# A change to a kernel

A Trainium2 kernel in raw Bass. Each change is traced through the code before it is run; then its result is given, and at the end why.

## The inputs

From the reference program:

~~~python
D_MODEL = 1024
BATCH = 1
SEQ = 256
DEPTH = 2
SSD_HEADS = 16
SSD_HEAD_DIM = 64
SSD_WIDTH = SSD_HEADS * SSD_HEAD_DIM
SSD_GROUPS = 4
SSD_STATE = 128
CONV_K = 4
SSD_CHUNK = 128
CONV_DIM = SSD_WIDTH + 2 * SSD_GROUPS * SSD_STATE
ATT_HEADS = 16
ATT_HEAD_DIM = 64
ATT_WIDTH = ATT_HEADS * ATT_HEAD_DIM
ATT_BRANCHES = ((128, 1), (512, 4), (2048, 16))
BAND_BLOCK = 128
MIX_WIDTH = SSD_WIDTH + ATT_WIDTH
IN_PROJ = SSD_WIDTH + CONV_DIM + SSD_HEADS + 3 * ATT_WIDTH
D_FF = 2816
EPS = 1e-6
DEPTH_2 = 1
CONV_DIM_2 = 512
CONV_WIDTH = 31
GLA_HEADS = 4
GLA_DK = 128
GLA_DV = 256
GLA_LOWRANK = 16
GLA_TAU = 16.0
GLA_CHUNK = 64
QK_DIM = GLA_HEADS * GLA_DK
V_DIM = GLA_HEADS * GLA_DV
N_BRANCH = 2
N_GROUPS = 4
EXPERTS_PER_GROUP = 8
N_EXPERTS = N_GROUPS * EXPERTS_PER_GROUP
TOP_K = 2
D_EXPERT = 512
N_MOD = 6
IN_SIZES = (2 * CONV_DIM_2, QK_DIM, QK_DIM, V_DIM, V_DIM, GLA_LOWRANK, N_BRANCH * D_MODEL)
_drawn_inputs = setup_inputs
def setup_inputs(seed=0):
    out = dict(first_inputs(seed))
    for name, value in second_inputs(seed + 1).items():
        if name != "x":
            out[name + "_2"] = value
    return out
def setup_inputs(seed=0):
    import zlib
    import numpy as np
    out = dict(_drawn_inputs(seed))
    spreads = {}
    factors = {'ffn1_norm': 3.5,
     'd_skip': 5.963,
     'ssd_norm': 3.205,
     'q_norm': 8.0,
     'k_norm': 8.0,
     'ffn2_norm': 5.293,
     'b_ada_2': 4.612,
     'g_norm1_2': 6.376,
     'b_dw_2': 64.0,
     'g_conv_ln_2': 64.0,
     'b_conv_ln_2': 200.0,
     'b_conv_pw_2': 157.92,
     'w_a2_2': 3.524,
     'b_a2_2': 34.582,
     'g_gla_norm_2': 8.0,
     'g_norm2_2': 5.044,
     'b_router_g_2': 22.965,
     'b_router_e_2': 80.078}
    for name, (base, spread) in spreads.items():
        noise = np.random.default_rng([zlib.crc32(name.encode()), seed]).standard_normal(out[name].shape)
        drawn = base * np.exp(spread * noise) if base else spread * noise
        out[name] = __import__('jax').numpy.asarray(drawn.astype(out[name].dtype))
    for name, factor in factors.items():
        out[name] = (out[name] * factor).astype(out[name].dtype)
    return out
~~~

## The kernel

This version passes the check below. Parts that the changes do not touch are left out, as marked.

~~~python
import itertools
from contextlib import ExitStack
import concourse.bass as bass
from concourse import mybir
import numpy as np
F32 = mybir.dt.float32
F32R = mybir.dt.float32r
U32 = mybir.dt.uint32
ALU = mybir.AluOpType
ACT = mybir.ActivationFunctionType
AX_X = mybir.AxisListType.X
P = 128
SEQ = 256
NT = SEQ // P
D = 1024
KD = D // P
DEPTH = 2
D_FF = 2816
NF = D_FF // P
EPS = 1e-6
# ... lines 21 to 27 left out
BLK = 256
# ... lines 29 to 32 left out
SLOTS = 4
SLOT = KD * BLK
SLOT_D = D
LOAD = 16
C_FFN1, C_MIX, C_FFN2, C_CW, C_CB, C_SSD, C_QN, C_KN = 0, 8, 16, 24, 88, 104, 112, 113
N_COLA = 114
CW2 = 512
NC2 = CW2 // P
CONV_W = 31
# ... lines 42 to 53 left out
CAP = 64
# ... lines 55 to 97 left out
def two_blocks(nc, d, out):
    fills = []
    slots, rows_d = [], []
    for l in range(DEPTH):
# ... lines 102 to 107 left out
        for j in range(8):
            fills += [(("qk", l, j), 1), (("bc", l, j), 1)]
        fills += [(("v", l, 0), 1), (("v", l, 1), 1), (("state", l), 2), (("v", l, 2), 1), (("off", l), 2),
                  (("v", l, 3), 1), (("qkt", l), 8), (("yt", l), 4), (("att", l), 2 * HEADS + 4),
                  (("norm", 3 * l + 2), 4), (("mod", 4 * l + 2), 1), (("ffn", 2 * l + 1), NF)]
        slots += [(("ffn", 2 * l), NF), (("win", l), 24), (("wout", l), 8), (("ffn", 2 * l + 1), NF)]
        rows_d += [(("ffn", 2 * l), NF), (("ffn", 2 * l + 1), NF)]
    U1 = 3 * DEPTH
    A1 = 4 * DEPTH
    fills += [(("mod", 4 * DEPTH - 1), 1), (("norm", U1), 4), ("modt", 1), ("shift", 1), ("a1", 1), (("qk2", 0), 1), ("a2", 2)]
    fills += [(("qk2", j), 1) for j in range(1, 4)]
# ... lines 119 to 125 stand in the diff
    slots += [("win2", N_PROJ2), ("pw", 2), ("glao", 4), ("wout2", 4), ("moe", EXPERTS * CPE)]
    rows_d += [("moe", EXPERTS * CPE)]
    BLOCKS = ("xbc", "z", "qk", "v", "qk2", "v2", "pc", "r", "gates", "ygla", "pwb")
    FILL, RING, ROWD = Order(fills), Order(slots), Order(rows_d)
    AF = attention_fills()
    ctx = ExitStack()
    with ctx:
        def sb(name, shape, dt=F32):
            return ctx.enter_context(nc.sbuf_tensor(name, shape, dt))
        def sem(name):
            return ctx.enter_context(nc.semaphore(name))
# ... lines 137 to 142 stand in the diff
        low_at = [0]
        def beside(to):
            if to > low_at[0]:
# ... lines 146 to 154 left out
        ue = over("ue", [KD, 2, 2 * CAP])
# ... lines 156 to 166 left out
        xnT = sb("xnT", [P, KD, SEQ])
# ... lines 168 to 184 left out
        at = [0]
# ... lines 186 to 198 left out
        xsc = part([NT, D])
# ... lines 200 to 202 left out
        after = at[0]
        at[0] = here
        xtok = part([NT, D])
        xdt = part([NT, D])
        at[0] = max(after, at[0])
        here = at[0]
        xc = part([NX, SEQ])
        after = at[0]
        at[0] = here
        xdec = part([D])
        prev = part([GROUPS, BLK])
        at[0] = after
# ... lines 215 to 235 left out
        ada = part([D])
        assert at[0] <= ARENA, at[0]
        at[0] = 2 * 2 * SEQ + NT * D
# ... lines 239 to 245 stand in the diff
        graw = part([GH, SEQ])
        bcum = part([GH, SEQ])
        here = at[0]
        lev_e = part([2, GH * SEQ])
        lev_qk = part([2, GH * SEQ])
        at[0] = here
        merged = part([KD, SEQ])
        at[0] = here + 4 * GH * SEQ
# ... lines 254 to 259 stand in the diff
        zsq = part([NC2, SEQ])
        mean = part([SEQ])
# ... lines 262 to 268 stand in the diff
        at[0] = here + 4 * GH * SEQ + 2 * GH * P + GH * P + KD * SEQ
        y2 = part([NT, D])
        rowf = part([3, D])
        assert at[0] <= ARENA, at[0]
        at[0] = A_X + 2 * KD * SEQ
# ... lines 274 to 282 left out
        at[0] = A_X
# ... lines 284 to 288 left out
        at[0] = A_OUT
# ... lines 290 to 315 left out
        loaded = [sem(f"loaded{s}") for s in range(SLOTS)]
        loaded_d = [sem(f"loaded_d{s}") for s in range(SLOTS)]
        freed_d = [sem(f"freed_d{s}") for s in range(SLOTS)]
        freed = [sem(f"freed{s}") for s in range(SLOTS)]
        filled = sem("filled")
        drained = [sem(f"drained{b}") for b in range(4)]
# ... lines 322 to 368 left out
        z_out = sem("z_out")
        pc_in = sem("pc_in")
        var2 = sem("var2")
        std2 = sem("std2")
        zn_ready = sem("zn_ready")
        zs_ready = sem("zs_ready")
        og_ready = sem("og_ready")
# ... lines 376 to 381 stand in the diff
        u2_ready = sem("u2_ready")
        rt_in = sem("rt_in")
# ... lines 384 to 403 left out
        dve_step = sem("dve_step")
# ... lines 405 to 408 left out
        def wait_filled(eng, m):
            eng.wait_ge(filled, fill_count(m))
        def wait_slot_read(eng, n0, i=0, j=0):
            n = n0 + j
            eng.wait_ge(freed[n % SLOTS], i + (n // SLOTS + 1))
        def wait_drained(eng, m0, i=0, j=0):
            m = m0 + j
            eng.wait_ge(drained[m % 4], i + (m // 4 + 1))
        def bank_of(m):
            return misc[:, m % 4, :]
# ... lines 419 to 430 left out
        def wait_split(eng, sems, n0, i=0, j=0):
            eng.wait_ge(sems[(n0 + j) % SLOTS], i + split_count(n0 + j))
        def wait_split_d(eng, sems, n0, i=0, j=0):
            eng.wait_ge(sems[(n0 + j) % SLOTS], i + ((n0 + j) // SLOTS + 1))
        def low_part(n):
            return ring_low[:, n % SLOTS, :].rearrange("p (k f) -> p k f", k=KD)
# ... lines 437 to 446 left out
        def wait_pair(eng, half, i, x):
            n = RING["moe"] + 4 * half + x
            eng.wait_ge(loaded[n % SLOTS], i * (2 * LOAD) + LOAD * (n // SLOTS + 1))
        def wait_pair_d(eng, half, i, c):
            n = ROWD["moe"] + 4 * half + c
            eng.wait_ge(loaded_d[n % SLOTS], i * (2 * LOAD) + LOAD * (n // SLOTS + 1))
        def wait_pair_read(eng, half, i, x):
            n = RING["moe"] + 4 * half + x
            eng.wait_ge(freed[n % SLOTS], i * 2 + (n // SLOTS + 1))
# ... lines 456 to 486 left out
        def _(sp):
            def claim(n0, i, j):
                n = n0 + j
                if n >= SLOTS or not isinstance(i, int):
                    sp.wait_ge(freed[n % SLOTS], i + n // SLOTS)
# ... lines 492 to 498 left out
            def load_down(n0, i, j, down, row):
                claim_d(n0, i, j)
                s = (n0 + j) % SLOTS
                sp.dma_start(ring_d[:, s, :], down[bass.ds(row, P), :]).then_inc(loaded_d[s], LOAD)
            def load_block(n0, i, j, w, col):
                claim(n0, i, j)
                n = n0 + j
                sp.dma_start(block_part(n), w[:, bass.ds(col, BLK)].rearrange("(k p) f -> p k f", p=P))\
                    .then_inc(loaded[n % SLOTS], LOAD)
            def load_rows(n0, i, j, w, r):
                claim(n0, i, j)
                n = n0 + j
                sp.dma_start(rows_part(n), w[bass.ds(r * 2 * P, 2 * P), :].rearrange("(a p) f -> p a f", p=P))\
                    .then_inc(loaded[n % SLOTS], LOAD)
# ... lines 513 to 562 left out
            for j in range(2):
                claim(n0 + j, 0, 0)
                sp.dma_start(pw_part(n0 + j), d["w_conv_pw_2"][0][:, j * 512:(j + 1) * 512]
                             .rearrange("(k p) f -> p k f", p=P)).then_inc(loaded[(n0 + j) % SLOTS], LOAD)
# ... lines 567 to 572 left out
            def load_expert(e, x, w):
                claim(RING["moe"], e, x)
                sp.dma_start(expert_part(ring, x), w[bass.ds(e * D, D), :].rearrange("(p k) f -> p k f", p=P)
                             [:, x % 2 * KH:(x % 2 + 1) * KH, :]).then_inc(loaded[(RING["moe"] + x) % SLOTS], LOAD)
# ... lines 577 to 583 left out
        def _(pe):
            def three(dst, wh, wl, mh, ml, start, stop, **kw):
                pe.matmul(dst, wh, ml, start=start, stop=False, **kw)
                pe.matmul(dst, wl, mh, start=False, stop=False, **kw)
                return pe.matmul(dst, wh, mh, start=False, stop=stop, **kw)
            def claim_bank(m0, i=0, j=0):
                m = m0 + j
                if m >= 4 or not isinstance(i, int):
                    pe.wait_ge(drained[m % 4], i + m // 4)
                return bank_of(m)
            def wait_slot(n0, i=0, j=0):
                n = n0 + j
                pe.wait_ge(loaded[n % SLOTS], i * LOAD + LOAD * (n // SLOTS + 1))
# ... lines 597 to 619 left out
            def norm(u):
                pe.wait_ge(xsc_ready, u - U1 + 1)
                turn(FILL["norm", u], xsc, range(4))
                for q in range(4):
                    wait_drained(pe, FILL["norm", u] + q)
            def gate_up(m0, n0, i, c, u=None):
                b = claim_bank(m0, i, c)
                for g in range(2):
# ... lines 628 to 630 left out
                    cs = slice(c % 2 * P, (c % 2 + 1) * P)
                    for k in range(KD):
                        if u is not None and g == 0 and k % 2 == 0:
                            wait_drained(pe, FILL["norm", u] + k // 2)
# ... lines 635 to 637 left out
            def down(m0, n0, d0, g0, i, c, start, stop):
# ... lines 639 to 645 left out
                for t, cc in quarters:
                    ts = slice(t * P, (t + 1) * P)
                    cs = slice(cc * 512, (cc + 1) * 512)
                    mm = three(acc[:, t, cs], hidh[:, q, ts], hidl[:, q, ts], high_r[:, dn % SLOTS, cs],
                               ring_d_low[:, dn % SLOTS, cs], start, stop, skip_group_check=True)
                    if c % 2 == 0 and t == 0:
                        mm.then_inc(freed[(n0 + c + cc) % SLOTS], 1)
# ... lines 653 to 669 left out
            def cols_out(m0, n0, i, j, src=xnT, u=None):
                wait_slot(n0, i, j)
                b = claim_bank(m0, i, j)
                w = block_part(n0 + j)
                for c in range(2):
                    for k in range(KD):
                        if u is not None and c == 0 and k % 2 == 0:
                            wait_drained(pe, FILL["norm", u] + k // 2)
# ... lines 678 to 683 stand in the diff
                w = block_part(n0 + j)
                for t in range(NT):
                    for k in range(KD):
                        mm = pe.matmul(b[:, t * BLK:(t + 1) * BLK], xnT[:, k, t * P:(t + 1) * P], w[:, k, :],
                                       start=(k == 0), stop=(k == KD - 1))
                mm.then_inc(freed[(n0 + j) % SLOTS], 1)
            def project(l, m, b):
                n = RING["win", l] + 8 + b
                wait_split(pe, low_in, n)
                to = claim_bank(m)
# ... lines 694 to 698 left out
                mm.then_inc(freed[n % SLOTS], 1)
# ... lines 700 to 787 left out
            def attention_and_out(l, a):
# ... lines 789 to 833 left out
                for h in range(HEADS + 3):
# ... lines 835 to 846 left out
                    if h in UNITS:
                        mm = out_rows(UNITS[h])
                        if UNITS[h] % 2:
                            mm.then_inc(freed[(n0 + UNITS[h] // 2) % SLOTS], 1)
# ... lines 851 to 854 left out
                out_rows(15, [1]).then_inc(freed[(n0 + 7) % SLOTS], 1)
            def modulation(p):
                pe.wait_ge(ada_ready, p + 1)
                b = claim_bank(FILL["mod", p])
# ... lines 859 to 861 left out
            def w_in2():
                n0 = RING["win2"]
                b = claim_bank(FILL["a1"])
                for k in range(KD):
# ... lines 866 to 872 stand in the diff
                            b = claim_bank(FILL["a2"] + q)
                            for hh in range(2):
                                h = 2 * q + hh
                                mm = pe.matmul(b[:, hh * SEQ:(hh + 1) * SEQ], wa2[:, h * DK:(h + 1) * DK],
                                               a1T[0:RANK, :], start=True, stop=True)
# ... lines 878 to 897 stand in the diff
            def pairs(k):
                if k == len(LEVELS):
                    for j in range(4):
                        wait_drained(pe, FILL["qk2", j])
                else:
                    pe.wait_ge(lev_qk_ready, k + 1)
                for t in range(NT):
                    b = claim_bank(FILL["pairs", k] + t)
# ... lines 906 to 948 left out
            def moment(k, name, src):
                pe.wait_ge(z_out, k + 1)
# ... lines 951 to 954 left out
            def conv_branch():
                pe.wait_ge(zs_ready, 1)
                for j in range(2):
# ... lines 958 to 960 left out
                    for q in range(2):
# ... lines 962 to 967 left out
                        mm.then_inc(freed[n % SLOTS] if q else filled, 1)
                pe.wait_ge(og_ready, 1)
# ... lines 970 to 982 left out
            def w_out2():
# ... lines 984 to 993 left out
                for r in range(2):
# ... lines 995 to 999 left out
                    mm.then_inc(freed[n % SLOTS], 1)
                for c in range(2):
                    for r in range(2, 4):
# ... lines 1003 to 1007 left out
                        if c == 1:
                            mm.then_inc(freed[n % SLOTS], 1)
                        elif r == 3:
                            mm.then_inc(acc_half, 1)
            def router():
                banks = [claim_bank(FILL["router"] + t) for t in range(NT)]
                for k in range(KD):
                    if k % 2 == 0:
                        wait_drained(pe, FILL["norm", U1 + 1] + k // 2)
# ... lines 1017 to 1030 left out
            def gathered_experts():
# ... lines 1032 to 1065 left out
                def down_e(i, half, j):
                    banks = [claim3(i, j + c) for c in range(2)]
                    for c in range(CPE):
                        wait_pair_split_d(pe, low_in_d, half, i, c)
                        s = (ROWD["moe"] + c) % SLOTS
                        for cc in range(2):
                            cs = slice(cc * 512, (cc + 1) * 512)
# ... lines 1073 to 1205 left out
        def _(pool):
# ... lines 1207 to 1243 left out
            for p in range(PIECES):
# ... lines 1245 to 1259 left out
                        load((u + 2) // KD, (u + 2) % KD)
                pool.nop().then_inc(ada_ready, 1)
            pool.wait_ge(modt_ready, 1)
            pool.dma_start(rows_d2[0:PIECES * KD, :], modt[0:PIECES * KD, 0:P]).then_inc(rows_out, 16)
            pool.dma_start(rows_d2[PIECES * KD:, :], modt[0:3 * KD, P:2 * P]).then_inc(rows_out, 16)
            pool.wait_ge(rows_out, 32)
            wait_slot_read(pool, RING["pw"] + 1)
            for i, (row, dst) in enumerate(((GA1, garow), (PIECES + 1, g1row), (SH2, shrow), (GA2, rowf[:, 0, :]),
                                            (PIECES + 2, rowf[:, 1, :]), (SHF, rowf[:, 2, :]))):
                pool.dma_start(dst, rows_d2[row * KD:(row + 1) * KD, :].rearrange("k p -> (k p)").partition_broadcast(P))\
                    .then_inc(rows_in if i else garow_in, 16)
        @block.scalar
        def _(act):
# ... lines 1273 to 1286 left out
            def norm(u, gain, dst=xnT, shift=None):
# ... lines 1288 to 1291 left out
            def rows_high(u, gain):
                for q in range(4):
                    wait_filled(act, FILL["norm", u] + q)
# ... lines 1295 to 1299 left out
            def rms(u, after_it):
# ... lines 1301 to 1305 left out
                act.activation(row_rstd[:, :], acc[:, 0, 0:SEQ], ACT.Copy).then_inc(row_ready, 1)
            def high_block(n0, i, j):
                s = (n0 + j) % SLOTS
                act.wait_ge(loaded[s], i * LOAD + LOAD * ((n0 + j) // SLOTS + 1))
                act.activation(high_b[:, s, :], ring[:, s, :], ACT.Copy).then_inc(high_in[s], 1)
            def high_rows(d0, i, c):
                s = (d0 + c) % SLOTS
                act.wait_ge(loaded_d[s], i * LOAD + LOAD * ((d0 + c) // SLOTS + 1))
                act.activation(high_r[:, s, :], ring_d[:, s, :], ACT.Copy).then_inc(high_in_d[s], 1)
# ... lines 1315 to 1354 left out
            def ssd_and_projections(l):
# ... lines 1356 to 1358 left out
                for q in range(4):
                    wait_drained(act, FILL["norm", 3 * l + 1] + q)
                act.activation(xh[:, :, :], xnT[:, :, :], ACT.Copy).then_inc(xs_high, 1)
                def high_w_block(b):
# ... lines 1363 to 1365 left out
                    act.wait_ge(loaded[n % SLOTS], LOAD * (n // SLOTS + 1))
                    act.activation(high_w(b), ring[:, n % SLOTS, :], ACT.Copy).then_inc(high_in[n % SLOTS], 1)
# ... lines 1368 to 1410 left out
                for j in range(4):
# ... lines 1412 to 1417 left out
                    if j == 1:
                        for q in range(2):
                            m = FILL["state", l] + q
                            wait_filled(act, m)
                            act.activation(prev[:, 2 * q:2 * q + 2, :], bank_of(m).rearrange("p (a b) -> p a b", a=2),
                                           ACT.Copy).then_inc(drained[m % 4], 1)
# ... lines 1424 to 1432 left out
            def attention(l):
                m0 = FILL["att", l]
                scale = HD ** -0.5
                def values_turned(q):
                    m = m0 + AF["Y", q]
                    wait_filled(act, m)
                    act.activation(yT[:, KD + 2 * q:KD + 2 * q + 2, :], bank_of(m).rearrange("p (a b) -> p a b", a=2),
                                   ACT.Copy).then_inc(drained[m % 4], 1)
                for h in range(HEADS + 2):
# ... lines 1442 to 1447 left out
                    if h >= 2:
# ... lines 1449 to 1453 left out
                        act.activation(pT[:, hh % 2, :], bank_of(m)[:, 0:3 * P], ACT.Copy).then_inc(pt_ready, 1)
# ... lines 1455 to 1464 left out
            def w_in2():
                m, n0 = FILL["a1"], RING["win2"]
                wait_filled(act, m)
                act.activation(a1T[0:RANK, :], bank_of(m)[0:RANK, 0:SEQ], ACT.Copy).then_inc(drained[m % 4], 1)
                def qk2_out(j):
                    evac(FILL["qk2", j], n0 + j, q2k2[:, 2 * j:2 * j + 2, :], 2, scale=DK ** -0.5 if j < 2 else 1.0)
                def v2_out(j):
# ... lines 1472 to 1507 stand in the diff
                    if j == 6:
                        act.wait_ge(zn_ready, 1)
                        for c in range(NC2):
                            ins = act.activation(zc[:, c, :], zc[:, c, :], ACT.Silu,
# ... lines 1512 to 1514 left out
            def gathered_experts():
                def high(i, half, x):
                    n = RING["moe"] + 4 * half + x
                    s = n % SLOTS
                    wait_pair(act, half, i, x)
                    act.activation(high_b[:, s, :], ring[:, s, :], ACT.Copy).then_inc(high_in[s], 1)
                def high_d(i, half, c):
                    s = (ROWD["moe"] + c) % SLOTS
                    wait_pair_d(act, half, i, c)
                    act.activation(high_r[:, s, :], ring_d[:, s, :], ACT.Copy).then_inc(high_in_d[s], 1)
                def copy3(i, j, dst, src):
                    act.activation(dst, src, ACT.Copy).then_inc(drained[(M0 + j) % 4], 1)
# ... lines 1527 to 1544 left out
                def tokens(i, groups, turn_=0):
                    for q in groups:
                        wait_pair_filled(act, i, F_TOKENS[q] if turn_ == 0 else q - 3)
                        act.activation(ue[:, 2 * q:2 * q + 2, :, 0:CAP],
                                       bank_of(M0 + TOKENS[q])[:, 0:2 * P].rearrange("p (a b c) -> p a b c", a=2, b=2),
                                       ACT.Copy).then_inc(ue_high, 1)
# ... lines 1551 to 1609 left out
            for l in range(DEPTH):
# ... lines 1611 to 1616 left out
                if not l:
                    for i, dst in enumerate((cola[:, 0, :], cola[:, 1, :], colb[:, :], colc[:, :])):
                        m = FILL["params"] + i
                        wait_filled(act, m)
                        act.activation(dst, bank_of(m)[:, 0:dst.shape[1]], ACT.Copy).then_inc(drained[m % 4], 1)
# ... lines 1622 to 1640 left out
            act.nop().then_inc(modt_ready, 1)
# ... lines 1642 to 1644 left out
            act.wait_ge(var_ready, U1 + 2)
# ... lines 1646 to 1648 left out
            for x_ in range(4):
                n = RING["moe"] + x_
                act.wait_ge(loaded[n % SLOTS], LOAD * (n // SLOTS + 1))
                act.activation(high_b[:, n % SLOTS, :], ring[:, n % SLOTS, :], ACT.Copy).then_inc(high_in[n % SLOTS], 1)
# ... lines 1653 to 1662 left out
            for t in range(NT):
                act.wait_ge(var_ready, U1 + 3 + t)
# ... lines 1665 to 1670 left out
        def _(dve):
# ... lines 1672 to 1676 left out
            def after_step(s):
                dve.wait_ge(dve_step, s)
            def link(ins):
                after_step(step(ins))
# ... lines 1681 to 1692 left out
            def rms(u):
# ... lines 1694 to 1697 left out
                dve.tensor_scalar(ss, ss, 1.0 / D, EPS, ALU.mult, ALU.add).then_inc(var_ready, 1)
                dve.wait_ge(std_ready, u + 1)
                link(dve.reciprocal(rstd, std))
                dve.nop().then_inc(rstd_ready, 1)
            def norm(u, gain, shift=None):
# ... lines 1703 to 1772 left out
            def add_x(u, factor, wait_last):
                for c in range(2):
# ... lines 1775 to 1778 left out
                    cs = slice(c * 512, (c + 1) * 512)
# ... lines 1780 to 1787 left out
            def ssd_and_projections(l):
                n0 = RING["win", l]
                rms(3 * l + 1)
                def low_w_block(b):
                    n = n0 + 8 + b
                    wait_split(dve, high_in, n)
                    dve.tensor_tensor(ring_low[:, n % SLOTS, :], ring[:, n % SLOTS, :],
                                      high_w(b).bitcast(F32), ALU.subtract).then_inc(low_in[n % SLOTS], 1)
# ... lines 1796 to 1798 left out
                for q in range(NX // 4):
# ... lines 1800 to 1818 left out
                    last = {}
# ... lines 1820 to 1866 left out
                dve.nop().then_inc(nac_ready, 1)
# ... lines 1868 to 1880 left out
                def decays(s):
# ... lines 1882 to 1892 left out
                    dve.nop().then_inc(seg_ready, 1)
# ... lines 1894 to 1921 left out
                dve.tensor_scalar(rq, rq, 1.0 / HD, EPS, ALU.mult, ALU.add).then_inc(sq_ready, 1)
# ... lines 1923 to 1931 left out
                for t in range(NT):
                    for c in range(2):
                        cs = slice(c * 512, (c + 1) * 512)
                        s = step(dve.tensor_tensor(xtok[:, t, cs], xtok[:, t, cs], acc[:, t, cs], ALU.add))
                after_step(s)
                dve.nop().then_inc(acc_free, 1)
                for q in range(2):
# ... lines 1939 to 1945 left out
                    cs = slice(q * 512, (q + 1) * 512)
# ... lines 1947 to 1950 left out
                dve.tensor_scalar(gs, gs, 1.0 / BLK, EPS, ALU.mult, ALU.add).then_inc(sq_ready, 1)
# ... lines 1952 to 1995 left out
            def modulation(p):
                m = FILL["mod", p]
                wait_filled(dve, m)
# ... lines 1999 to 2008 stand in the diff
                    wait_filled(dve, m)
                    for hh in range(2):
# ... lines 2011 to 2013 left out
                    ins.then_inc(drained[m % 4], 1)
                for q in range(2):
# ... lines 2016 to 2021 stand in the diff
                for h in range(GH):
                    for t in range(NT):
                        ts = slice(t * P, (t + 1) * P)
                        s = step(dve.tensor_tensor_scan(bcum[:, h, ts], lev_e[:, 1, 0:P], graw[:, h, ts], 0.0,
                                                        ALU.mult, ALU.add))
                after_step(s)
            def level(s, part_):
# ... lines 2029 to 2052 left out
                ev, ov, qv, kv = (a.rearrange("p (n w) -> p n w", w=width) for a in
                                  (e, o, q2k2[:, 0:GH, :].rearrange("p h s -> p (h s)"),
                                   q2k2[:, GH:2 * GH, :].rearrange("p h s -> p (h s)")))
                dve.tensor_tensor(ov[:, :, first], ev[:, :, first], kv[:, :, first], ALU.mult)
                dve.tensor_tensor(ov[:, :, second], ev[:, :, second], qv[:, :, second], ALU.mult)\
                    .then_inc(lev_qk_ready, 1)
# ... lines 2059 to 2068 stand in the diff
                    for k, c in itertools.islice(taps, n):
                        if k == 0:
                            last[c] = step(dve.tensor_scalar(zc[:, c, :], zpad[:, c, 0:SEQ], colc[:, c:c + 1],
                                                             colb[:, B_DW + c:B_DW + c + 1], ALU.mult, ALU.add))
                        else:
                            after_step(last[c])
                            last[c] = step(dve.scalar_tensor_tensor(
                                out=zc[:, c, :], in0=zpad[:, c, k:k + SEQ],
                                scalar=colc[:, k * NC2 + c:k * NC2 + c + 1], in1=zc[:, c, :],
                                op0=ALU.mult, op1=ALU.add))
                dve.wait_ge(masks_in, 16)
                for k in range(len(LEVELS) + 1):
                    if k + 2 <= len(LEVELS):
                        dve.wait_ge(lev_qk_ready, k + 1)
                        level(k + 2, 0)
                    if k == 4:
                        for j in range(4):
# ... lines 2086 to 2091 stand in the diff
                        m = FILL["pairs", k] + t
                        wait_filled(dve, m)
                        dve.copy_predicated(attn[:, t * GH:(t + 1) * GH, :],
                                            masks[:, k:k + 1, :].bitcast(U32).to_broadcast([P, GH, P]),
                                            bank_of(m).rearrange("p (a b) -> p a b", a=GH))\
                            .then_inc(drained[m % 4], 1)
# ... lines 2098 to 2114 stand in the diff
                    dve.tensor_scalar(rg[:, 2 * q:2 * q + 2, :], bank_of(m).rearrange("p (a b) -> p a b", a=2),
                                      1.0 / DV, EPS, ALU.mult, ALU.add).then_inc(drained[m % 4], 1)
# ... lines 2117 to 2123 stand in the diff
                o4 = oT.rearrange("p (h c) s -> p h c s", h=GH)
                for c in range(2):
                    s = step(dve.tensor_tensor(o4[:, :, c, :], o4[:, :, c, :], rg, ALU.mult))
                after_step(s)
                for k in range(KD):
                    ins = dve.scalar_tensor_tensor(out=oT[:, k, :], in0=oT[:, k, :],
# ... lines 2130 to 2151 stand in the diff
                for q in range(4):
                    m = FILL["pwa", 0] + q
                    if q % 2:
# ... lines 2155 to 2173 left out
                dve.nop().then_inc(merged_ready, 1)
# ... lines 2175 to 2180 left out
                for c in range(2):
                    if c:
                        wait_slot_read(dve, RING["wout2"] + 3)
                    else:
                        dve.wait_ge(acc_half, U1 + 1)
                    cs = slice(c * 512, (c + 1) * 512)
                    for t in range(NT):
                        s = step(dve.tensor_tensor(xsc[:, t, cs], acc[:, t, cs], garow[:, cs], ALU.mult))
                    for t in range(NT):
                        after_step(s - 1 + t)
                        last = step(dve.tensor_tensor(x[:, t, cs], x[:, t, cs], xsc[:, t, cs], ALU.add))
                    after_step(last)
                    dve.nop().then_inc(x_ready, 1)
                dve.nop().then_inc(acc_free, 1)
            def routing():
# ... lines 2196 to 2225 left out
                dve.tensor_tensor(rt_pd, rt_m2, rt_m1, ALU.subtract).then_inc(rt_in, 1)
# ... lines 2227 to 2259 left out
            def gathered_experts():
# ... lines 2261 to 2278 left out
                def low_part_of(i, half, x, part_):
                    wait_pair_split(dve, high_in, half, i, x)
                    s, cs = (RING["moe"] + x) % SLOTS, slice(part_ * SLOT // 2, (part_ + 1) * SLOT // 2)
# ... lines 2282 to 2285 left out
                def low_d(i, half, c):
                    wait_pair_split_d(dve, high_in_d, half, i, c)
                    s = (ROWD["moe"] + c) % SLOTS
                    dve.tensor_tensor(ring_d_low[:, s, :], ring_d[:, s, :], high_r[:, s, :].bitcast(F32),
                                      ALU.subtract).then_inc(low_in_d[s], 1)
                def hidden_e(i, half):
# ... lines 2292 to 2303 left out
                    dve.tensor_tensor(he[half][:, :, ls], hid_e[:, :, hs], he[half][:, :, hs].bitcast(F32),
                                      ALU.subtract).then_inc(hid_low, 1)
                def outs(i, half):
                    rows_ = slice(half * CAP, (half + 1) * CAP)
                    for c in range(2):
                        cs = slice(c * 512, (c + 1) * 512)
# ... lines 2310 to 2366 left out
                for t in range(NT):
                    dve.wait_ge(scattered, t + 1)
                    for c in range(2):
                        cs = slice(c * 512, (c + 1) * 512)
                        ins = dve.tensor_tensor(y2[:, t, cs], acc[:, t, cs], rowf[:, 0, cs], ALU.mult)
                    ins.then_inc(y_ready, 1)
            def experts():
# ... lines 2374 to 2382 left out
                def add_expert(i, half):
                    dve.wait_ge(acc_free, i * 2 + (A1 + 1 + half))
                    wait_pair_summed(dve, half, i, CPE - 1)
                    for t in range(NT):
                        for c in range(2):
                            cs = slice(c * 512, (c + 1) * 512)
# ... lines 2389 to 2509 left out
~~~

## The check

Each version is built for the chip and then run in the instruction-level simulator with its race detector on. The run must end, and the outputs must be finite and agree with the reference within bounds. A version can fail by a data race, a semaphore race, a deadlock, NaN or inf, wrong values, a read of memory that it has not written, or a refusal by the build. The simulator fills memory that was never written with NaN and refuses most reads of bytes that still belong to an earlier tile.

## Change 1, to the kernel above

~~~diff
--- before.py
+++ after.py
@@ -119,7 +119,7 @@
     for k in range(len(LEVELS) + 1):
         fills += [(("pc" if k < 4 else "v2", k % 4), 1), (("pairs", k), 2)]
     fills += [(("r", 0), 1), ("cross", 1), (("r", 1), 1), ("o", GH), (("r", 2), 1), (("r", 3), 1), ("osum", 2)]
-    fills += [(("gates", j), 1) for j in range(3)] + [("mean", 1), (("gates", 3), 1), (("gates", 4), 1), ("var", 1)]
+    fills += [(("gates", j), 1) for j in range(4)] + [("mean", 1), (("gates", 4), 1), ("var", 1)]
     fills += [(("gates", j), 1) for j in range(5, 8)]
     fills += [(("pwa", 0), 1), (("pwb", 0), 1), (("pwa", 1), 1), (("pwb", 1), 1), ("ygla", 4), (("norm", U1 + 1), 4), ("router", 2),
               ("count", 1), ("moe", 7 + EXPERTS // 2 * 16)]
@@ -137,6 +137,13 @@
         with nc.sbuf_tensor("ring", [P, SLOTS, SLOT], F32) as ring, \
                 nc.sbuf_tensor("ring_d", [P, SLOTS, SLOT_D], F32) as ring_d, \
                 nc.sbuf_tensor("arena", [P, ARENA], F32) as arena:
+            pass
+        A_PC, A_RT, A_OSQ = 8192, 10240, 26368
+        rings = SLOTS * SLOT + SLOTS * SLOT_D
+        with nc.sbuf_tensor("pad_pc", [P, rings + A_PC], F32), nc.sbuf_tensor("in_pc", [P, KD, SEQ], F32R) as in_pc, \
+                nc.sbuf_tensor("in_rT", [P, KD, SEQ], F32R) as in_rT, \
+                nc.sbuf_tensor("pad_osq", [P, A_OSQ - A_RT - KD * SEQ], F32), \
+                nc.sbuf_tensor("u2l", [P, KD, SEQ], F32R) as u2l:
             pass
         ring_low = sb("ring_low", [P, SLOTS, SLOT], F32R)
         ring_d_low = sb("ring_d_low", [P, SLOTS, SLOT_D], F32R)
@@ -239,7 +246,9 @@
         masks = part([len(LEVELS) + 1, P])
         q2k2 = part([2 * GH, SEQ])
         v2 = part([NT, D])
+        assert at[0] == A_PC
         pc = part([2 * NC2, SEQ])
+        assert at[0] == A_RT
         rT = part([KD, SEQ])
         gT = part([2 * KD, SEQ])
         a1T = part([SEQ])
@@ -254,6 +263,7 @@
         attn = part([2 * GH, P])
         across = part([GH, P])
         oT = part([KD, SEQ])
+        assert at[0] == A_OSQ
         osq = part([KD, SEQ])
         zpad = part([NC2, SEQ + CONV_W - 1])
         zc = part([NC2, SEQ])
@@ -262,7 +272,16 @@
         assert at[0] <= ARENA, at[0]
         rg = graw
         rgs = bcum
-        modt = xsc[:, 0, 0:2 * P]
+        modt = arena[:, 0:2 * P]
+        u2h = ue[:, :, :, :].rearrange("p a b c -> p a (b c)")
+        osq = q2k2
+        W2_SPLIT = (1, 2, 3, 4, 5, 6, 7, 14, 15, 16, 17, 18, 19, 20, 21, 22, 23)
+        def w2_high_home(b):
+            if b % 3 < 2:
+                a = ring_d_low[:, 2 * (b % 3):2 * (b % 3) + 2, :].rearrange("p a b -> p (a b)")
+            else:
+                a = (in_rT if W2_SPLIT[b] < 8 else in_pc).rearrange("p a b -> p (a b)")
+            return a.rearrange("p (k f) -> p k f", k=KD)
         garow, g1row = (a.rearrange("p a b -> p (a b)") for a in (graw, bcum))
         shrow = lev_qk[:, 1, :]
         rows_d2 = nc.dram_tensor("rows_scratch", [PIECES * KD + 3 * KD, P], F32, kind="Internal").ap()
@@ -376,6 +395,10 @@
         merged_ready = sem("merged_ready")
         gains_ready = sem("gains_ready")
         modt_ready = sem("modt_ready")
+        u2_high = sem("u2_high")
+        w2_high = sem("w2_high")
+        w2_low = sem("w2_low")
+        pc_read = sem("pc_read")
         rows_out = sem("rows_out")
         garow_in = sem("garow_in")
         rows_in = sem("rows_in")
@@ -678,6 +701,20 @@
                         mm = pe.matmul(b[:, c * SEQ:(c + 1) * SEQ], w[:, k, c * P:(c + 1) * P], src[:, k, :],
                                        start=(k == 0), stop=(k == KD - 1))
                 mm.then_inc(freed[(n0 + j) % SLOTS], 1)
+            def cols_split(m, j):
+                n = RING["win2"] + j
+                if j not in W2_SPLIT:
+                    return cols_out(m, n, 0, 0)
+                b = W2_SPLIT.index(j)
+                pe.wait_ge(w2_low, b + 1)
+                bank = claim_bank(m)
+                wh, wl = w2_high_home(b), low_part(n)
+                for c in range(2):
+                    cs = slice(c * P, (c + 1) * P)
+                    for k in range(KD):
+                        mm = three(bank[:, c * SEQ:(c + 1) * SEQ], wh[:, k, cs], wl[:, k, cs], u2h[:, k, :],
+                                   u2l[:, k, :], k == 0, k == KD - 1)
+                mm.then_inc(freed[n % SLOTS], 1)
             def toks_out(m0, n0, i, j):
                 wait_slot(n0, i, j)
                 b = claim_bank(m0, i, j)
@@ -866,7 +903,7 @@
                     mm = pe.matmul(b[0:RANK, 0:SEQ], wa1[:, k, :], xnT[:, k, :], start=(k == 0), stop=(k == KD - 1))
                 mm.then_inc(filled, 1)
                 for j in range(4):
-                    cols_out(FILL["qk2", j], n0 + j, 0, 0)
+                    cols_split(FILL["qk2", j], j)
                     if j == 0:
                         wait_drained(pe, FILL["a1"])
                         for q in range(2):
@@ -878,20 +915,20 @@
                             mm.then_inc(filled, 1)
                 for k in range(len(LEVELS) + 1):
                     if k < 4:
-                        cols_out(FILL["pc", k], n0 + 4 + k, 0, 0)
+                        cols_split(FILL["pc", k], 4 + k)
                     else:
                         toks_out(FILL["v2", k - 4], n0 + 4 + k, 0, 0)
                     pairs(k)
-                cols_out(FILL["r", 0], n0 + 12, 0, 0)
+                cols_split(FILL["r", 0], 12)
                 cross()
-                cols_out(FILL["r", 1], n0 + 13, 0, 0)
+                cols_split(FILL["r", 1], 13)
                 attended()
-                cols_out(FILL["r", 2], n0 + 14, 0, 0)
-                cols_out(FILL["r", 3], n0 + 15, 0, 0)
+                cols_split(FILL["r", 2], 14)
+                cols_split(FILL["r", 3], 15)
                 squares()
                 for j in range(8):
-                    cols_out(FILL["gates", j], n0 + 16 + j, 0, 0)
-                    if j == 2:
+                    cols_split(FILL["gates", j], 16 + j)
+                    if j == 3:
                         moment(0, "mean", zc)
                     if j == 4:
                         moment(1, "var", zsq)
@@ -1472,36 +1509,63 @@
                     evac(FILL["v2", j], n0 + 8 + j, v2[:, :, j * BLK:(j + 1) * BLK], 2)
                 def r_out(j):
                     evac(FILL["r", j], n0 + 12 + j, rT[:, 2 * j:2 * j + 2, :], 2, ACT.Silu)
+                def high(b):
+                    n = n0 + W2_SPLIT[b]
+                    act.wait_ge(loaded[n % SLOTS], LOAD * (n // SLOTS + 1))
+                    if b >= 3:
+                        wait_slot_read(act, n0 + W2_SPLIT[b - 3])
+                    if b == 8:
+                        act.wait_ge(pc_read, 1)
+                    act.activation(w2_high_home(b).rearrange("p k f -> p (k f)"), ring[:, n % SLOTS, :], ACT.Copy)\
+                        .then_inc(w2_high, 1)
+                for q in (1, 3):
+                    wait_drained(act, FILL["norm", U1] + q)
+                act.activation(u2h, xnT[:, :, :], ACT.Copy).then_inc(u2_high, 1)
+                high(0)
+                high(1)
                 qk2_out(0)
-                qk2_out(1)
+                high(2)
                 act.wait_ge(gl_ready, 1)
                 s = step(act.activation(lev_e[:, 0, :], lev_e[:, 0, :], ACT.Exp))
                 act.wait_ge(act_step, s)
                 act.activation(lev_e[:, 0, :], lev_e[:, 0, :], ACT.Ln, bias=1.0).then_inc(gl_log, 1)
+                qk2_out(1)
+                high(3)
                 qk2_out(2)
+                high(4)
                 decay_exp(0)
                 decay_exp(1)
                 qk2_out(3)
+                high(5)
                 for j in range(4):
                     evac(FILL["pc", j], n0 + 4 + j, pc[:, 2 * j:2 * j + 2, :], 2, ACT.Copy if j < 2 else ACT.Sigmoid)
                     decay_exp(j + 2)
+                    if j == 0:
+                        high(6)
                 for j in range(4):
                     v2_out(j)
                     if j < 2:
                         decay_exp(j + 6)
+                high(7)
                 r_out(0)
+                high(8)
                 r_out(1)
                 for h in range(GH):
                     m = FILL["o"] + h
                     wait_filled(act, m)
                     act.activation(oT[:, 2 * h:2 * h + 2, :], bank_of(m).rearrange("p (a b) -> p a b", a=2),
                                    ACT.Copy).then_inc(drained[m % 4], 1)
+                high(9)
                 r_out(2)
+                high(10)
                 r_out(3)
+                high(11)
                 act.wait_ge(var2, 1)
                 act.activation(rgs, rg, ACT.Sqrt).then_inc(std2, 1)
                 for j in range(8):
                     evac(FILL["gates", j], n0 + 16 + j, gT[:, 2 * j:2 * j + 2, :], 2, ACT.Sigmoid)
+                    if j < 5:
+                        high(12 + j)
                     if j == 4:
                         act.wait_ge(var2, 2)
                         act.activation(mean, mean, ACT.Sqrt).then_inc(std2, 1)
@@ -1999,10 +2063,20 @@
                 dve.tensor_tensor(mod[:, p, :], bank_of(m)[:, 0:KD], colb[:, B_ADA + KD * p:B_ADA + KD * (p + 1)],
                                   ALU.add).then_inc(drained[m % 4], 1)
                 wait_drained(dve, m)
+            def low_of(b):
+                n = RING["win2"] + W2_SPLIT[b]
+                dve.wait_ge(w2_high, b + 1)
+                dve.tensor_tensor(ring_low[:, n % SLOTS, :], ring[:, n % SLOTS, :],
+                                  w2_high_home(b).rearrange("p k f -> p (k f)").bitcast(F32), ALU.subtract)\
+                    .then_inc(w2_low, 1)
             def decays2():
                 link(dve.memset(attn.rearrange("p a b -> p (a b)"), 0.0))
                 link(dve.memset(lev_e[:, 1, 0:P], 1.0))
                 link(dve.memset(zpad[:, :, 0:CONV_W - 1], 0.0))
+                dve.wait_ge(u2_high, 1)
+                dve.tensor_tensor(u2l[:, :, :], xnT[:, :, :], u2h.bitcast(F32), ALU.subtract)
+                low_of(0)
+                low_of(1)
                 flat = graw.rearrange("p h s -> p (h s)")
                 for q in range(2):
                     m = FILL["a2"] + q
@@ -2016,6 +2090,7 @@
                     wait_drained(dve, FILL["a2"] + q)
                 dve.scalar_tensor_tensor(out=lev_e[:, 0, :], in0=flat, scalar=-1.0, in1=flat, op0=ALU.mult,
                                          op1=ALU.min).then_inc(gl_ready, 1)
+                low_of(2)
                 dve.wait_ge(gl_log, 1)
                 link(dve.scalar_tensor_tensor(out=flat, in0=flat, scalar=0.0, in1=lev_e[:, 0, :],
                                               op0=ALU.min, op1=ALU.subtract))
@@ -2059,10 +2134,12 @@
             def branches():
                 level(0, 0)
                 level(1, 0)
+                low_of(3)
                 for j in range(4):
                     wait_drained(dve, FILL["qk2", j])
                 level(0, 1)
                 level(1, 1)
+                low_of(4)
                 last = [0] * NC2
                 taps = iter([(k, c) for k in range(CONV_W) for c in range(NC2)])
                 def convolve(n):
@@ -2086,6 +2163,7 @@
                             wait_drained(dve, FILL["pc", j])
                         link(dve.tensor_tensor(zpad[:, :, CONV_W - 1:], pc[:, 0:NC2, :], pc[:, NC2:2 * NC2, :],
                                                ALU.mult))
+                        dve.nop().then_inc(pc_read, 1)
                     if k >= 4:
                         convolve(10)
                     for t in range(NT):
@@ -2098,17 +2176,22 @@
                         wait_drained(dve, m)
                     if k + 2 <= len(LEVELS):
                         level(k + 2, 1)
+                    if k < 2:
+                        low_of(5 + k)
                 convolve(12)
                 m = FILL["cross"]
                 wait_filled(dve, m)
                 dve.tensor_copy(across.rearrange("p a b -> p (a b)"), bank_of(m)).then_inc(drained[m % 4], 1)
-                convolve(32)
+                low_of(7)
+                convolve(16)
+                low_of(8)
+                convolve(8)
                 for h in range(GH):
                     wait_drained(dve, FILL["o"] + h)
                 dve.tensor_tensor(osq, oT, oT, ALU.mult).then_inc(o_sq, 1)
-                convolve(CONV_W * NC2)
-                after_step(last[NC2 - 1])
-                dve.nop().then_inc(z_out, 1)
+                low_of(9)
+                convolve(16)
+                low_of(10)
                 for q in range(2):
                     m = FILL["osum"] + q
                     wait_filled(dve, m)
@@ -2117,7 +2200,34 @@
                 for q in range(2):
                     wait_drained(dve, FILL["osum"] + q)
                 dve.nop().then_inc(var2, 1)
-                dve.wait_ge(std2, 1)
+                convolve(12)
+                low_of(11)
+                convolve(12)
+                low_of(12)
+                convolve(CONV_W * NC2)
+                for c in range(NC2):
+                    after_step(last[c])
+                dve.nop().then_inc(z_out, 1)
+                low_of(13)
+                m = FILL["mean"]
+                wait_filled(dve, m)
+                dve.tensor_scalar(mean, bank_of(m)[:, 0:SEQ], 1.0 / CW2, None, ALU.mult).then_inc(drained[m % 4], 1)
+                wait_drained(dve, m)
+                link(dve.tensor_tensor(zc, zc, mean.unsqueeze(1).to_broadcast([P, NC2, SEQ]), ALU.subtract))
+                dve.tensor_tensor(zsq, zc, zc, ALU.mult).then_inc(z_out, 1)
+                low_of(14)
+                m = FILL["var"]
+                wait_filled(dve, m)
+                dve.tensor_scalar(mean, bank_of(m)[:, 0:SEQ], 1.0 / CW2, EPS, ALU.mult, ALU.add)\
+                    .then_inc(drained[m % 4], 1)
+                wait_drained(dve, m)
+                dve.nop().then_inc(var2, 1)
+                low_of(15)
+                dve.wait_ge(std2, 2)
+                link(dve.reciprocal(mean, mean))
+                dve.tensor_tensor(zc, zc, mean.unsqueeze(1).to_broadcast([P, NC2, SEQ]), ALU.mult)\
+                    .then_inc(zn_ready, 1)
+                low_of(16)
                 link(dve.reciprocal(rg, rgs))
                 for j in range(4):
                     wait_drained(dve, FILL["r", j])
@@ -2130,22 +2240,6 @@
                                                    scalar=colb[:, B_GLA + k:B_GLA + k + 1], in1=rT[:, k, :],
                                                    op0=ALU.mult, op1=ALU.mult)
                 ins.then_inc(og_ready, 1)
-                m = FILL["mean"]
-                wait_filled(dve, m)
-                dve.tensor_scalar(mean, bank_of(m)[:, 0:SEQ], 1.0 / CW2, None, ALU.mult).then_inc(drained[m % 4], 1)
-                wait_drained(dve, m)
-                link(dve.tensor_tensor(zc, zc, mean.unsqueeze(1).to_broadcast([P, NC2, SEQ]), ALU.subtract))
-                dve.tensor_tensor(zsq, zc, zc, ALU.mult).then_inc(z_out, 1)
-                m = FILL["var"]
-                wait_filled(dve, m)
-                dve.tensor_scalar(mean, bank_of(m)[:, 0:SEQ], 1.0 / CW2, EPS, ALU.mult, ALU.add)\
-                    .then_inc(drained[m % 4], 1)
-                wait_drained(dve, m)
-                dve.nop().then_inc(var2, 1)
-                dve.wait_ge(std2, 2)
-                link(dve.reciprocal(mean, mean))
-                dve.tensor_tensor(zc, zc, mean.unsqueeze(1).to_broadcast([P, NC2, SEQ]), ALU.mult)\
-                    .then_inc(zn_ready, 1)
             def merge():
                 for j in range(8):
                     wait_drained(dve, FILL["gates", j])
~~~

### Trace

1. Hunks in order.
- `fills`: gates 0-3 now come before `mean`, then gate 4, then `var` (bank numbers).
- Allocation: `in_pc`, `in_rT` and `u2l` as F32R views over arena columns 8192, 10240 and 26368.
- Two layout asserts, then a third for `A_OSQ`.
- `modt` moves to `arena[:, 0:2 * P]`. `u2h` lies on `ue`, `osq` on `q2k2`. `W2_SPLIT` and `w2_high_home` are added.
- Semaphores `u2_high`, `w2_high`, `w2_low`, `pc_read`.
- PE: `cols_split` with three products replaces `cols_out` for 17 blocks, and the mean moment moves to after gate 3.
- ACT: `high(b)` calls are interleaved with the evacuations, and `u2h` is written.
- DVE: `low_of(b)` calls, the `u2l` write, `pc_read`, a new split of the convolution. The mean/var normalisation moves ahead of the `rg` reciprocal and the `og_ready` product.

2. Views. The pads skip `rings + A_PC` columns, where `rings` is ring plus ring_d. `in_pc` is KD*SEQ = 2048 wide, 8192 to 10240, the same as `pc` (8*256). `in_rT` ends at 12288. The pad is 26368-10240-2048 = 14080, so `u2l` starts at 26368 and ends at 28416, inside the span of the original `osq`. The asserts tie the layout. A high home is 2*1024 = 2048 columns = KD*BLK. Shapes agree. What lies beneath `ue`, and what used arena columns 0:256, is in lines left out.

3. Homes. For b%3 == 2: b=2 (j=3) and b=5 (j=6) use `in_rT`; b=8, 11, 14 (j=15, 18, 21) use `in_pc`. Does `r_out(0)` overwrite `in_rT` while PE still reads j=6? ACT waits for the `freed` count of r0's block, issued on PE after pc2. Matmuls complete in program order, so this closes. Does `high(8)` overwrite `pc` too soon? `act.wait_ge(pc_read, 1)` follows a linked multiply reading both halves of `pc`. It closes.

4. Reuse of a home: `high(b)` waits for the freed count of `W2_SPLIT[b - 3]`. b=3 waits for j=1, b=9 for j=7, b=16 for j=20. Each is the last reader of that home. `low_of(b)` writes `ring_low` slot n%4 after `w2_high`, which follows `loaded`, which follows the claim of the slot's earlier block. PE has read that block by then.

5. Early deadlock? ACT issues high(0), high(1), qk2_out(0) (unsplit j=0), high(2), then waits for `gl_ready`. DVE runs low 0 and 1, the a2 work, `gl_ready`, low 2. No cycle. high(3) needs j=1 freed, hence low 0: done. high(4) needs j=2, low 1: done. Then come decay_exp 0 and 1, which level part 1 needs. high(5) needs j=3, low 2: done. DVE runs low 3 and low 4 before the pairs, while pc0 and pc1 need just these. Low 5 follows pairs 0 and feeds pc2; low 6 follows pairs 1 and feeds pc3. high(6) waits only for j=4.

6. Late deadlock? high(7) and high(8) need j=5 and j=6 freed, both earlier. high(10) needs j=14, after r_out(2); high(11) needs j=15, after r_out(3). high(12+j) follows gate j. DVE: low 12, end of convolution, `z_out` 1, low 13 (high 13 is after gate 1). PE: gate 3 uses low 12, then the mean moment. Gate 4 uses low 13. DVE then handles mean, second `z_out`, low 14 (high 14 after gate 2), var, `var2`, low 15 (after gate 3), and waits for `std2` 2. ACT at j == 4 does high(16), whose reader j=20 is done, before the sqrt. No cycle. PE order gates 0-3, mean, gate 4, var equals the new fills, so the banks agree.

7. `u2h` read of `xnT`: ACT waits only for drains 1 and 3. Are 0 and 2 covered? ACT has already waited for `filled` of a1; PE's a1 matmuls read every k of `xnT`, after the `wait_drained` calls that end PE's `norm`, whose own call is in left-out lines. No failure can be shown here. `u2l` is followed on DVE by low_of(0), whose increment PE awaits; DVE is a strict FIFO, though the Trainium skill warns about same-engine reads of fresh data. No DVE instruction reads `u2l`.

8. `osq` over `q2k2`: written after all four `o` banks are drained, and PE issued the pairs that read `q2k2` earlier. It closes. `convolve` stops at 124 taps, and `z_out` waits for all four `last[c]`.

9. Now the block moved on DVE. Which waits relied on its old order? `rg = graw`, `rgs = bcum`, and also `garow, g1row = (... for a in (graw, bcum))`. Pool writes these by DMA: `pool.dma_start(dst, ...)`, with `garow` the first dst. Its guards are `pool.wait_ge(rows_out, 32)` and `wait_slot_read(pool, RING["pw"] + 1)`.

10. Before the change: DVE did reciprocal of `rg`, the multiplies by `rg`, `og_ready`, then mean and var, then `zn_ready`. ACT at j == 6 waited for `zn_ready` before SiLU, leading to `zs_ready`. PE waits `pe.wait_ge(zs_ready, 1)`, multiplies the pw blocks and frees them. Freed pw+1 therefore followed the DVE reads of `rg` and `rgs`.

11. After: `.then_inc(zn_ready, 1)`, then `low_of(16)`, then `link(dve.reciprocal(rg, rgs))`, waits for the r drains, then two `dve.tensor_tensor(o4[:, :, c, :], ..., rg, ALU.mult)`, and last `og_ready`. Does anything else make pw wait for these? Gate 7 on PE waits for `w2_low` 17, that is low_of(16), before the reciprocal. pwa0, pwb0, pwa1 and pwb1 claim the banks of var, gates 5, 6 and 7. ACT drains the gates, and DVE drained var earlier. The `og_ready` wait in `conv_branch` is printed after the pw loop whose `mm.then_inc(freed[n % SLOTS] if q else filled, 1)` releases Pool.

12. So could Pool be held by its other wait? `rows_out` 32 counts two DMAs from `modt`, finished independently of `rg`. Lines 958-960 are left out, but the printed chain contains no wait on `og_ready` or any DVE increment after `zn_ready` other than low_of(16). The DMA writes to `graw` and `bcum` are thus unordered with DVE's reciprocal (reads `bcum`, writes `graw`) and its reads of `rg`. The engines are independent and synchronise only by semaphores, as the Trainium skill states in its architecture page, so elapsed time gives no order.

13. Do the other Pool destinations share this? `shrow` is `lev_qk`, whose pair readers finished long before. `rowf` covers zpad, zc and most of zsq, whose readers precede pw's release. Only `garow` and `g1row` lose their ordering.

14. Weighing: the ring, home and bank chains hold, and no cycle appears in the interleaving. The unordered DMA writes over `rg`/`rgs` exist on every schedule as missing order, whichever side arrives first. Finite wrong values could follow but the race detector should report first. Forecast: a data race between Pool's row loads and DVE's GLA normalisation.

Verdict before the run: it fails with a data race (chance of passing: 10 in 100).

### Result

The version failed with a data race.

~~~text
RaceCondition: Single-core race (core 0)
WRITE(arena) without proper synchronization with prior op READ(arena) which is DVE instruction #1578, but this WRITE is only synchronized with DVE instructions through #1575. The current op is SDMA packets on SWDGE queue 0 (qPoolDynamic) engines 0,1,2,3,4,5,6,7,8,9,10,11,12,13,14,15 (#105 on engine 0).
Prior Instruction I-12292 : DVE TensorTensor out=[dt.float32@arena_set+24576:[[32512, 128], [512, 4], [1, 256]]] in=[dt.float32@arena_set+24576:[[32512, 128], [512, 4], [1, 256]], dt.float32@arena_set+16640:[[32512, 128], [1, 1024]]] op=AluOpType.mult  update:S[dve_step]++1
Current Instruction I-8333 :  PL DMACopy wait:S[freed1]>=45 out=[dt.float32@arena_set+16640:[[32512, 128], [1, 1024]]] in=[dt.float32@rows_scratch_set+2048:[[0, 128], [1, 1024]]] queue=qPoolDynamic mode=Copy oob_is_err=True cce_op=AluOpType.bypass single_packet=False ant_dge_precooked=False  update:S[garow_in]+=16
~~~

## Trying a fix

Step 12 found it: arena+16640 is `graw`; DVE #1578 reads it as `rg`, and Pool's `garow` DMA waits only for `freed1` at 45. Pool needs `og_ready`, which follows every `rg` and `rgs` access and so also covers `g1row`; DVE's new order stays.

~~~diff
--- before.py
+++ after.py
@@ -1302,4 +1302,5 @@
             pool.wait_ge(rows_out, 32)
             wait_slot_read(pool, RING["pw"] + 1)
+            pool.wait_ge(og_ready, 1)
             for i, (row, dst) in enumerate(((GA1, garow), (PIECES + 1, g1row), (SH2, shrow), (GA2, rowf[:, 0, :]),
                                             (PIECES + 2, rowf[:, 1, :]), (SHF, rowf[:, 2, :]))):
~~~

The last `rg` multiply is awaited through `after_step(s)` before the products that end in `og_ready`, so both row DMAs now follow the reciprocal and both multiplies. No printed step before `og_ready` needs the row data, so no cycle appears. The slot wait still guards `rowf`. The remaining risk is a fault hidden by this stop, such as what shares the new `modt` columns or `ue`, whose neighbours are left out. Chance of passing: 85 in 100.

The patched version passed the check.

The run confirms that waiting for `og_ready` closes the race and hides no second fault in the simulator; the patched version was not run on a chip. "waits only for `freed1` at 45" is false: `pool.wait_ge(rows_out, 32)` stands before it, though that wait orders none of DVE's `rg` work. The patch cures the fault. As all six loads follow the wait, the `shrow` and `rowf` loads lose their overlap with the `rg` work.

## Why change 1 failed

A semaphore wait protects only the work ordered before the increment that it counts. That is read from the code's semaphore chain, with the Trainium skill's statement that engines synchronise only by semaphores.

Before the change, the multiplies by `rg` came before `zn_ready` on DVE. The slot count that Pool awaited followed that increment through `zs_ready` and the pw matmuls, so it covered them without naming them. The change issues `zn_ready` and `low_of(16)` before the reciprocal and the multiplies, so the same count no longer covers them; the reported read is the second multiply, whose output starts at the `c == 1` half of `oT`. On a chip an early DMA would corrupt `rg`; whether the timing there would let it come early was not tested.

The trace in hindsight. Steps 9 to 12 decided it, and they hold: the alias, the old chain through `zn_ready`, and the new chain that reaches DVE no further than `low_of(16)`.

Step 5 is false where it says "high(6) waits only for j=4": `high` also waits on `loaded[n % SLOTS]` for block j=7. The conclusion stands, since that load needs j=3 freed.

Steps 2, 7 and 12 rested partly on left-out lines: what lies under `ue` and `modt`, the call of PE's `norm`, and lines 958-960. The message shows that whatever those last lines wait for did not cover the multiply. The pass of the patched version settles the other doubts, and the home, bank and cycle checks of steps 3 to 8, for the simulator alone.

To carry over. When a block that ends in a semaphore increment is moved ahead of other work on its engine, list every later access elsewhere that conflicts with that work and was ordered behind it only through this increment, among them writes to what the work reads or writes, reads of what it writes, and in PSUM any access by another engine, reads included, to a bank and quadrant that the work touches. Include DMAs on buffers that alias the work's operands under another name.
